# A change to a kernel

A Trainium2 kernel in Tile. Each change is traced through the code before it is run; then its result is given, and at the end why.

## The inputs

From the reference program:

~~~python
D_MODEL = 1024
BATCH = 1
SEQ = 256
DEPTH = 2
N_HEADS_MLA = 8
MLA_QK_NOPE = 64
MLA_QK_ROPE = 32
MLA_V = 64
MLA_Q_RANK = 768
MLA_KV_RANK = 256
MLA_QK = MLA_QK_NOPE + MLA_QK_ROPE
N_HEADS_SB = 8
SB_HEAD = 64
N_HEADS_MOBA = 8
MOBA_HEAD = 64
MOBA_BLOCK = 256
MOBA_TOPK = 3
MOBA_Q_CHUNK = 32
Q_BLOCK = 128
ROPE_THETA = 500000.0
PARTIAL_ROPE_DIM = MOBA_HEAD // 4
D_FF = 4 * D_MODEL
N_BRANCH = 3
EPS = 1e-6
NEG_INF = -1e30
W_MLA = N_HEADS_MLA * MLA_V
W_SB = N_HEADS_SB * SB_HEAD
W_MOBA = N_HEADS_MOBA * MOBA_HEAD
IN_SPLITS = (MLA_Q_RANK, MLA_KV_RANK, MLA_QK_ROPE, 3 * W_SB, 3 * W_MOBA, N_BRANCH * D_MODEL)
D_IN = sum(IN_SPLITS)
SPLIT_POINTS = [int(v) for v in np.cumsum(IN_SPLITS)[:-1]]
kernel_name = "hybrid_mla_stickbreak_moba_adaln"
_drawn_inputs = setup_inputs
def setup_inputs(seed: int = 0) -> dict:
    key = jax.random.key(seed)
    ks = jax.random.split(key, 24)
    f32 = jnp.float32
    def nrm(k, shape, fan_in):
        return jax.random.normal(k, shape, f32) * (fan_in ** -0.5)
    def gain(k, shape):
        return 1.0 + 0.02 * jax.random.normal(k, shape, f32)
    L = DEPTH
    return {
        "x": jax.random.normal(ks[0], (BATCH, SEQ, D_MODEL), f32),
        "c": jax.random.normal(ks[1], (BATCH, D_MODEL), f32),
        "positions": jnp.broadcast_to(jnp.arange(SEQ, dtype=jnp.int32)[None, :], (BATCH, SEQ)),
        "w_ada": nrm(ks[2], (L, D_MODEL, 6 * D_MODEL), D_MODEL),
        "b_ada": 0.02 * jax.random.normal(ks[3], (L, 6 * D_MODEL), f32),
        "norm1_g": gain(ks[4], (L, D_MODEL)),
        "norm2_g": gain(ks[5], (L, D_MODEL)),
        "w_in": nrm(ks[6], (L, D_MODEL, D_IN), D_MODEL),
        "q_norm_g": gain(ks[7], (L, MLA_Q_RANK)),
        "w_uq": nrm(ks[8], (L, MLA_Q_RANK, N_HEADS_MLA * MLA_QK), MLA_Q_RANK),
        "kv_norm_g": gain(ks[9], (L, MLA_KV_RANK)),
        "w_ukv": nrm(ks[10], (L, MLA_KV_RANK, N_HEADS_MLA * (MLA_QK_NOPE + MLA_V)), MLA_KV_RANK),
        "w_o_mla": nrm(ks[11], (L, W_MLA, D_MODEL), W_MLA),
        "w_o_sb": nrm(ks[12], (L, W_SB, D_MODEL), W_SB),
        "w_o_moba": nrm(ks[13], (L, W_MOBA, D_MODEL), W_MOBA),
        "w_out": nrm(ks[14], (L, D_MODEL, D_MODEL), D_MODEL),
        "w_ff1": nrm(ks[15], (L, D_MODEL, D_FF), D_MODEL),
        "w_ff2": nrm(ks[16], (L, D_FF, D_MODEL), D_FF),
        "final_norm_g": gain(ks[17], (D_MODEL,)),
    }
def setup_inputs(seed=0):
    import zlib
    import numpy as np
    out = dict(_drawn_inputs(seed))
    spreads = {}
    factors = {'norm1_g': 5.169, 'norm2_g': 2.8, 'q_norm_g': 8.0, 'kv_norm_g': 8.0, 'final_norm_g': 2.905}
    for name, (base, spread) in spreads.items():
        noise = np.random.default_rng([zlib.crc32(name.encode()), seed]).standard_normal(out[name].shape)
        drawn = base * np.exp(spread * noise) if base else spread * noise
        out[name] = __import__('jax').numpy.asarray(drawn.astype(out[name].dtype))
    for name, factor in factors.items():
        out[name] = (out[name] * factor).astype(out[name].dtype)
    return out
~~~

## The kernel

This version passes the check below.

~~~python
import math
from contextlib import ExitStack
import numpy as np
import concourse.bass as bass
import concourse.tile as tile
from concourse import mybir
from concourse._compat import with_exitstack
F32 = mybir.dt.float32
F32R = mybir.dt.float32r
BF = mybir.dt.bfloat16
I32 = mybir.dt.int32
AF = mybir.ActivationFunctionType
OP = mybir.AluOpType
AX = mybir.AxisListType
L = 2
D = 1024
S = 256
KT = D // 128
EPS = 1e-6
NEG = -1e30
TWO_PI = 2.0 * math.pi
PI_SAFE = 3.1415925
MAGIC = 12582912.0
C_ONE, C_INV, C_SEL = 0, 128, 130
C_E = 131
C_ID, C_RM, C_RB, C_U, C_MSM, C_MSB = 131, 259, 387, 515, 643, 771
C_W = 899
WS, WB, AHEAD = 3, 3, 2
ADA_V0, ADA_V1 = False, False
@with_exitstack
def trunk(ctx, tc, xT, cT, pos, consts, vecs, gfin, wada, win, wkpe, wuq, wukv, wo, wout, wff1, wff2, out):
    nc = tc.nc
    cpool = ctx.enter_context(tc.tile_pool(name="const", bufs=1))
    wpool = ctx.enter_context(tc.tile_pool(name="w", bufs=1))
    big = ctx.enter_context(tc.tile_pool(name="big", bufs=1))
    work = ctx.enter_context(tc.tile_pool(name="work", bufs=1))
    psum = ctx.enter_context(tc.tile_pool(name="psum", bufs=1, space=bass.MemoryType.PSUM))
    def mmps(name):
        return psum.tile([128, 2, 256], F32, name=name, tag="mm", bufs=3)
    def atps(name):
        return psum.tile([128, 2, 512], F32, name=name, tag="at", bufs=2)
    def msps(name):
        return psum.tile([128, 512], F32, name=name, tag="ms", bufs=1)
    def slot(name, dt=F32, shape=(128, 8, 256)):
        return big.tile(list(shape), dt, name=name, tag="slot", bufs=8)
    def t512(name, dt=F32):
        return work.tile([128, 2, 256], dt, name=name, tag="t512", bufs=4)
    def t768(name):
        return work.tile([128, 2, 384], F32, name=name, tag="t768", bufs=4)
    def t256(name):
        return work.tile([128, 256], F32, name=name, tag="t256", bufs=5)
    cst = cpool.tile([128, C_W], F32, name="cst")
    x = cpool.tile([128, KT, S], F32, name="x")
    ct = cpool.tile([128, KT], F32, name="ct")
    vec = cpool.tile([128, L, 72], F32, name="vec")
    gf = cpool.tile([128, KT], F32, name="gf")
    posi = work.tile([128, S], I32, name="posi", tag="t256", bufs=5)
    nc.sync.dma_start(ct, cT)
    nc.sync.dma_start(posi, bass.AP(tensor=pos.tensor, offset=pos.offset, ap=[[0, 128], [1, S]]))
    ident = cst[:, C_ID:C_ID + 128]
    rot_m = cst[:, C_RM:C_RM + 128]
    rot_b = cst[:, C_RB:C_RB + 128]
    upper = cst[:, C_U:C_U + 128]
    ones = cst[:, C_ONE:C_ONE + 128]
    msk = cpool.tile([128, 3, 128], BF, name="msk")
    ident_b, mask_sm, mask_sb = (msk[:, i, :] for i in range(3))
    neg_ones = cpool.tile([128, 128], F32, name="neg_ones")
    sel = cst[:, C_SEL:C_SEL + 1]
    def bc(ap):
        return ap[:, None, :].to_broadcast([128, 2, ap.shape[-1]])
    tab = cpool.tile([128, 4, S], F32, name="tab")
    cosm, cosb, sinm, sinb = (tab[:, i, :] for i in range(4))
    def table_angles():
        posf = t256("posf")
        nc.vector.tensor_copy(posf, posi)
        c1 = 6.28125
        c2 = np.array([TWO_PI - c1], np.float32).view(np.uint32)
        c2 = float((c2 & np.uint32(0xFFFFF000)).view(np.float32)[0])
        c3 = TWO_PI - c1 - c2
        ang = wpool.tile([128, 4, S], F32, name="ang", tag="wh", bufs=WB)
        n = wpool.tile([128, 4, S], F32, name="turns", tag="wl", bufs=WB)
        for i in range(4):
            nc.vector.tensor_scalar(ang[:, i, :], posf, cst[:, C_INV + i % 2:C_INV + i % 2 + 1], None, op0=OP.mult)
        nc.vector.tensor_scalar(n[:, 0:2, :], ang[:, 0:2, :], 1.0 / TWO_PI, 0.25, op0=OP.mult, op1=OP.add)
        nc.vector.tensor_scalar(n[:, 2:4, :], ang[:, 2:4, :], 1.0 / TWO_PI, None, op0=OP.mult)
        nc.vector.tensor_scalar(n, n, MAGIC, None, op0=OP.add)
        nc.vector.tensor_scalar(n, n, MAGIC, None, op0=OP.subtract)
        for c in (c1, c2, c3):
            nc.vector.scalar_tensor_tensor(ang, n, -c, ang, op0=OP.mult, op1=OP.add)
        nc.vector.tensor_scalar(ang[:, 0:2, :], ang[:, 0:2, :], math.pi / 2, None, op0=OP.add)
        nc.vector.tensor_scalar(ang, ang, PI_SAFE, -PI_SAFE, op0=OP.min, op1=OP.max)
        return ang
    joint = "natural_log_exp_and_others"
    tc.keep_in_program_order(nc.scalar.preload_act_table_set(joint))
    def sigmoid(dst, src, tmp):
        nc.scalar.activation(tmp, src, AF.Abs)
        nc.scalar.activation(tmp, tmp, AF.Exp, scale=-1.0)
        nc.scalar.activation(tmp, tmp, AF.Ln, bias=1.0)
        nc.vector.scalar_tensor_tensor(tmp, src, 0.0, tmp, op0=OP.min, op1=OP.subtract)
        nc.scalar.activation(dst, tmp, AF.Exp)
    csil = cpool.tile([128, KT], F32, name="csil")
    ctmp = cpool.tile([128, KT], F32, name="ctmp")
    sigmoid(csil, ct, ctmp)
    nc.vector.tensor_mul(csil, csil, ct)
    c32 = cpool.tile([128, KT, 32], F32, name="c32")
    nc.vector.tensor_copy(c32, csil[:, :, None].to_broadcast([128, KT, 32]))
    tc.no_sync_barrier()
    class Job:
        def __init__(self, src, f, parts, raw=False):
            self.src, self.f, self.parts, self.raw = src, f, parts, raw
    jobs = []
    side = []
    state = {"dma": 0, "split": 0}
    PIECES = 4
    def fetch(i):
        job = jobs[i]
        job.ws = wpool.tile([128, 2048], F32, name="ws", tag="ws", bufs=WS)
        o = 0
        for src in (job.src if isinstance(job.src, list) else [job.src]):
            n = src.shape[-1]
            nc.sync.dma_start(job.ws[:, o:o + n], src)
            o += n
            yield
    def fetch_to(i):
        while state["dma"] <= min(i, len(jobs) - 1):
            for _ in fetch(state["dma"]):
                pass
            state["dma"] += 1
    def split_piece():
        i, pc = divmod(state["split"], PIECES)
        if i >= len(jobs):
            return
        job = jobs[i]
        if job.raw:
            state["split"] += PIECES
            return
        if pc == 0:
            job.wh = wpool.tile([128, 2048], F32R, name="wh", tag="wh", bufs=WB)
            job.wl = wpool.tile([128, 2048], F32R, name="wl", tag="wl", bufs=WB)
        n = job.f // PIECES
        a = slice(pc * n, pc * n + n)
        nc.scalar.activation(job.wh[:, a], job.ws[:, a], AF.Copy)
        nc.vector.tensor_sub(job.wl[:, a], job.ws[:, a], job.wh[:, a].bitcast(F32))
        state["split"] += 1
    def split_to(i, pc):
        while state["split"] < min(PIECES * i + pc, PIECES * len(jobs)):
            split_piece()
    def pump():
        for g in list(side[:2]):
            if g[1] > 0:
                g[1] -= 1
                continue
            try:
                g[1] = next(g[0])
            except StopIteration:
                side.remove(g)
    def drain():
        while side:
            pump()
    def spawn(g):
        side.append([g, 0])
    def run(i):
        job = jobs[i]
        fetch_to(i + WS - 1)
        n = len(job.parts)
        split_to(i, PIECES)
        for j, part in enumerate(job.parts):
            split_to(i + AHEAD, PIECES * j // n + 1)
            part(*((job.ws,) if job.raw else (job.wh, job.wl)))
            split_to(i + AHEAD, PIECES * (j + 1) // n)
            pump()
    def split(dh, dl, src):
        nc.scalar.activation(dh, src, AF.Copy)
        nc.vector.tensor_sub(dl, src, dh.bitcast(F32))
    mods = [cpool.tile([128, 48], F32, name=f"mod{l}") for l in range(L)]
    ada_ws = {}
    def ada_fetch(l, chunk, halves=(0, 1)):
        for half in halves:
            t = slot("adaw")
            nc.sync.dma_start(t, wada[l, 2 * chunk + half].rearrange("p (k s) -> p k s", s=256))
            ada_ws[l, chunk, half] = t
    ada_ps = {}
    def ada_mm(l, chunk, alt=False):
        ps = mmps("adaps").rearrange("p a b -> p (a b)") if alt else msps("adaps")
        for half in range(2):
            ws = ada_ws.pop((l, chunk, half)).rearrange("p k s -> p (k s)")
            for i in range(4):
                nc.tensor.matmul(ps[32 * i:32 * i + 32, :], c32[:, 4 * half + i, :],
                                 ws[:, i * 512:(i + 1) * 512], start=half == 0, stop=half == 1,
                                 tile_position=(0, 32 * i))
        ada_ps[l, chunk] = ps
    def ada_acc(l, chunk):
        acc = work.tile([128, 512], F32, name="adaacc", tag="t512", bufs=4)
        nc.scalar.activation(acc, ada_ps[l, chunk], AF.Copy)
        ada_ps[l, chunk] = acc
    def ada_col(l, chunk, pick):
        acc = ada_ps[l, chunk]
        pc = mmps("adacol").rearrange("p a b -> p (a b)")
        for j in range(4):
            nc.tensor.matmul(pc[:, j:j + 1], acc[:, j * 128:(j + 1) * 128], pick, start=True, stop=True)
        ada_ps[l, chunk] = pc
    def ada_add(l, chunk):
        s = slice(4 * chunk, 4 * chunk + 4)
        nc.vector.tensor_add(mods[l][:, s], ada_ps.pop((l, chunk))[:, :4], vec[:, l, s])
    def ada_fin(l, chunk):
        ada_acc(l, chunk)
        ada_col(l, chunk, sel)
        ada_add(l, chunk)
    def ada_jobs(l, chunk, vec_engine):
        def part(half):
            def go(ws):
                if vec_engine:
                    if half == 0:
                        ada_ps[l, chunk] = work.tile([128, 512], F32, name="adav", tag="t512", bufs=4)
                    acc = ada_ps[l, chunk]
                    for i in range(4):
                        c = csil[:, 4 * half + i:4 * half + i + 1]
                        w = ws[:, i * 512:(i + 1) * 512]
                        if half == 0 and i == 0:
                            nc.vector.tensor_scalar(acc, w, c, None, op0=OP.mult)
                        else:
                            nc.vector.scalar_tensor_tensor(acc, w, c, acc, op0=OP.mult, op1=OP.add)
                else:
                    if half == 0:
                        ada_ps[l, chunk] = msps("adaps")
                    ps = ada_ps[l, chunk]
                    for i in range(4):
                        nc.tensor.matmul(ps[32 * i:32 * i + 32, :], c32[:, 4 * half + i, :],
                                         ws[:, i * 512:(i + 1) * 512], start=half == 0, stop=half == 1,
                                         tile_position=(0, 32 * i))
                if half == 1:
                    side.insert(0, [ada_fin_gen(l, chunk, vec_engine), 0])
            return go
        for half in range(2):
            pending.append(Job(wada[l, 2 * chunk + half], 2048, [part(half)], raw=True))
    pending = []
    every = {"n": 0, "k": 2}
    def add_job(job):
        jobs.append(job)
        every["n"] += 1
        if pending and every["n"] % every["k"] == 0:
            jobs.append(pending.pop(0))
    def flush():
        while pending:
            jobs.append(pending.pop(0))
    def ada_fin_gen(l, chunk, vec_engine):
        if not vec_engine:
            ada_acc(l, chunk)
        yield 0
        ada_col(l, chunk, ones[:, 0:1] if vec_engine else sel)
        ada_add(l, chunk)
    def col(l, sec, kt):
        return mods[l][:, sec * 8 + kt:sec * 8 + kt + 1]
    class Rms:
        def __init__(self, n, pairs):
            self.n, self.m, self.i = n, pairs, 0
        def square(self, a, b):
            sq = t512("sq")
            nc.scalar.activation(sq[:, 0, :], a, AF.Square)
            nc.scalar.activation(sq[:, 1, :], b, AF.Square)
            if self.i == 0:
                self.acc = work.tile([128, S], F32, name="sacc", tag="rr", bufs=2)
                nc.vector.tensor_add(self.acc, sq[:, 0, :], sq[:, 1, :])
            else:
                nc.vector.tensor_add(sq[:, 0, :], sq[:, 0, :], sq[:, 1, :])
                nc.vector.tensor_add(self.acc, self.acc, sq[:, 0, :])
            self.i += 1
        def sum(self):
            if self.i == self.m:
                self.ps = msps("ssum")
                nc.tensor.matmul(self.ps[:, :S], ones, self.acc, start=True, stop=True)
        def root(self):
            v = t256("v")
            nc.vector.tensor_scalar(v, self.ps[:, :S], 1.0 / self.n, EPS, op0=OP.mult, op1=OP.add)
            y = t256("y")
            nc.scalar.activation(y, v, AF.Ln)
            nc.scalar.activation(y, y, AF.Exp, scale=-0.5)
            nc.vector.tensor_mul(v, v, y)
            nc.vector.scalar_tensor_tensor(v, v, -0.5, y, op0=OP.mult, op1=OP.mult)
            r = work.tile([128, S], F32, name="rr", tag="rr", bufs=2)
            nc.vector.scalar_tensor_tensor(r, v, 1.5, y, op0=OP.add, op1=OP.mult)
            return r
    hh = cpool.tile([128, KT, S], F32R, name="hh")
    hl = cpool.tile([128, KT, S], F32R, name="hl")
    def x_pair(u):
        return x[:, 2 * u, :], x[:, 2 * u + 1, :]
    def gain(l, gofs, sc, ks=(0, KT), gs=None):
        if gs is None:
            gs = cpool.tile([128, KT], F32, name=f"gs{l}{sc}")
        a, b = ks
        nc.vector.scalar_tensor_tensor(gs[:, a:b], mods[l][:, sc * 8 + a:sc * 8 + b], 1.0,
                                       vec[:, l, gofs + a:gofs + b], op0=OP.add, op1=OP.mult)
        return gs
    def modulate(l, r, gs, sh, ks=range(KT)):
        ts = {}
        for k in list(ks) + [None]:
            if k is not None:
                ts[k] = t256("ht")
                nc.vector.scalar_tensor_tensor(ts[k], x[:, k, :], gs[:, k:k + 1], r, op0=OP.mult, op1=OP.mult)
                nc.scalar.activation(hh[:, k, :], ts[k], AF.Identity, bias=col(l, sh, k))
            if k is None or k > ks[0]:
                b = ks[-1] if k is None else k - 1
                nc.vector.scalar_tensor_tensor(hl[:, b, :], ts[b], col(l, sh, b), hh[:, b, :].bitcast(F32),
                                               op0=OP.add, op1=OP.subtract)
    def mm3(o, wh, wl, ah, al, first, last):
        nc.tensor.matmul(o, wh, ah, start=first, stop=False)
        nc.tensor.matmul(o, wh, al, start=False, stop=False)
        nc.tensor.matmul(o, wl, ah, start=False, stop=last)
    def half(ps, i, wh, wl, kts, ncol, c, ah, al):
        for k in range(kts):
            c0 = k * ncol + c
            mm3(ps[:, i, :], wh[:, c0:c0 + 128], wl[:, c0:c0 + 128], ah[:, k, :], al[:, k, :],
                k == 0, k == kts - 1)
    def job(src, f, kts, act, done, ncol=256, before=None, outer=False):
        cell = {}
        def part(j, i):
            def go(wh, wl):
                if i == 0:
                    if j == 0 and before:
                        before()
                    cell["ps"] = mmps("ps")
                ah, al = act()
                half(cell["ps"], i, wh, wl, kts, ncol, j * 256 + i * 128, ah, al)
                if i == 1:
                    done(cell["ps"], j)
            return go
        def both(wh, wl):
            ps = mmps("ps")
            ah, al = act()
            for k in range(kts):
                for i in range(2):
                    c = k * ncol + i * 128
                    for n, (w, a) in enumerate(((wh, ah), (wh, al), (wl, ah))):
                        nc.tensor.matmul(ps[:, i, :], w[:, c:c + 128], a[:, k, :],
                                         start=i == 0 and k == 0 and n == 0, stop=k == kts - 1 and n == 2,
                                         skip_group_check=True)
            done(ps, 0)
        if outer:
            add_job(Job(src, f, [both]))
            return
        add_job(Job(src, f, [part(j, i) for j in range(min(ncol, 512) // 256) for i in range(2)]))
    def v_job(src, cell, u, done=None):
        st = {}
        def part(t):
            def go(wh, wl):
                if t == 0:
                    if u == 0:
                        cell["v"] = work.tile([128, 2, 512], F32, name="v", tag="v", bufs=2)
                    st["ps"] = mmps("vps")
                ps = st["ps"]
                for k in range(KT):
                    s = slice(k * 256, k * 256 + 256)
                    mm3(ps[:, t, :], hh[:, k, t * 128:t * 128 + 128], hl[:, k, t * 128:t * 128 + 128],
                        wh[:, s], wl[:, s], k == 0, k == KT - 1)
                if t == 1:
                    nc.scalar.activation(cell["v"][:, :, u * 256:u * 256 + 256], ps, AF.Copy)
                    if done:
                        done()
            return go
        add_job(Job(src, 2048, [part(0), part(1)]))
    def v_part(ps, t, wh, wl, o, ks, first):
        for k in ks:
            s = slice(o, o + 256)
            o += 256
            for n, (a, w) in enumerate(((hh, wh), (hh, wl), (hl, wh))):
                nc.tensor.matmul(ps[:, t, :], a[:, k, t * 128:t * 128 + 128], w[:, s],
                                 start=first and t == 0 and k == ks[0] and n == 0,
                                 stop=not first and k == ks[-1] and n == 2, skip_group_check=True)
    def first_jobs(qk_done, sbv, start):
        banks = {}
        def bank(u):
            if u not in banks:
                if u < 4:
                    t = atps("first")
                    for n in range(2):
                        banks[u + n] = t[:, n, :].rearrange("p (a b) -> p a b", b=256)
                else:
                    banks[u] = mmps("first")
            return banks[u]
        def part(u, i, hi):
            def go(wh, wl):
                ps = bank(u)
                o = 1024 * (u % 2)
                ks = range(4 * hi, 4 * hi + 4)
                if u < 4:
                    for k in ks:
                        c = o + (k - 4 * hi) * 256 + i * 128
                        for n, (w, a) in enumerate(((wh, hh), (wh, hl), (wl, hh))):
                            nc.tensor.matmul(ps[:, i, :], w[:, c:c + 128], a[:, k, :],
                                             start=not hi and i == 0 and k == 0 and n == 0,
                                             stop=bool(hi) and k == KT - 1 and n == 2, skip_group_check=True)
                    if hi and i:
                        qk_done(u)(ps, 0)
                else:
                    v_part(ps, i, wh, wl, o, ks, not hi)
                    if hi and i:
                        if u == 4:
                            sbv["v"] = work.tile([128, 2, 512], F32, name="v", tag="v", bufs=2)
                        nc.scalar.activation(sbv["v"][:, :, (u - 4) * 256:(u - 3) * 256], ps, AF.Copy)
                        if u == 5:
                            start()
            return go
        for hi in range(2):
            for u in (0, 2, 4):
                jobs.append(Job([win[0, u + n][:, hi * 1024:hi * 1024 + 1024] for n in range(2)], 2048,
                                [part(u + n, i, hi) for n in range(2) for i in range(2)]))
    def av(pT, v, p, oh, ol):
        po = mmps("po")
        for h in range(2):
            d = slice(64 * h, 64 * h + 64)
            vc = slice(p * 128 + 64 * h, p * 128 + 64 * h + 64)
            nc.tensor.matmul(po[d, 0, :], v[:, 0, vc], pT[:, h, 0:256], start=True, stop=False,
                             tile_position=(0, 64 * h))
        for h in range(2):
            d = slice(64 * h, 64 * h + 64)
            vc = slice(p * 128 + 64 * h, p * 128 + 64 * h + 64)
            nc.tensor.matmul(po[d, 0, 128:256], v[:, 1, vc], pT[:, h, 256:384], start=False, stop=True,
                             tile_position=(0, 64 * h))
        split(oh[:, p, :], ol[:, p, :], po[:, 0, :])
    def masked(ps, cols, mask, stop):
        nc.tensor.matmul(ps[:, cols], ident_b, mask, start=False, stop=stop, skip_group_check=True)
    def sb_attn(qk, v, p, out):
        z = atps("z")
        for s in range(2):
            for h in range(2):
                d = slice(64 * h, 64 * h + 64)
                q, k = qk[d, 2 * p, :], qk[d, 2 * p + 1, :]
                if s == 0:
                    nc.tensor.matmul(z[:, h, 0:256], k[:, 0:128], q, start=True, stop=False, skip_group_check=True)
                else:
                    nc.tensor.matmul(z[:, h, 256:384], k[:, 128:256], q[:, 128:256], start=False, stop=False,
                                     skip_group_check=True)
        for h in range(2):
            for c in (0, 256):
                masked(z[:, h, :], slice(c, c + 128), mask_sb, True)
        l = t768("l")
        zv = z[:, :, 0:384]
        nc.scalar.activation(l, zv, AF.Abs)
        nc.scalar.activation(l, l, AF.Exp, scale=-1.0)
        nc.scalar.activation(l, l, AF.Ln, bias=1.0)
        nc.vector.scalar_tensor_tensor(l, zv, 0.0, l, op0=OP.max, op1=OP.add)
        yield 1
        for h in range(2):
            for o, w, c in ((0, upper, l[:, h, 0:256]), (128, neg_ones, l[:, h, 256:384]),
                            (256, upper, l[:, h, 256:384])):
                nc.tensor.matmul(z[:, h, o:o + c.shape[-1]], w, c, start=False, stop=True, skip_group_check=True)
        a = t768("a")
        nc.scalar.activation(a, zv, AF.Exp)
        yield 0
        av(a, v, p, *out)
    def sm_attn(qs, ks, v, p, o, scale):
        s = atps("s")
        for h in range(2):
            nc.tensor.matmul(s[:, h, 0:128], qs[h][:, 0:128], ks[h][:, 0:128], start=True, stop=False,
                             skip_group_check=True)
        for h in range(2):
            nc.tensor.matmul(s[:, h, 128:384], qs[h][:, 128:256], ks[h], start=False, stop=False,
                             skip_group_check=True)
        for h in range(2):
            for c in (0, 256):
                masked(s[:, h, :], slice(c, c + 128), mask_sm, True)
        st = work.tile([128, 12], F32, name="st", tag="st", bufs=4)
        nc.vector.tensor_reduce(st[:, 0:2], s[:, :, 0:128], axis=AX.X, op=OP.max)
        nc.vector.tensor_reduce(st[:, 2:4], s[:, :, 128:384], axis=AX.X, op=OP.max)
        nc.vector.tensor_scalar(st[:, 4:8], st[:, 0:4], -scale, None, op0=OP.mult)
        e = t768("e")
        for i, (a, b) in enumerate(((0, 128), (128, 384))):
            for h in range(2):
                c = 2 * i + h
                nc.scalar.activation(e[:, h, a:b], s[:, h, a:b], AF.Exp, scale=scale,
                                     bias=st[:, 4 + c:5 + c], accum_out=st[:, 8 + c:9 + c])
        yield 0
        nc.vector.reciprocal(st[:, 0:4], st[:, 8:12])
        for i, (a, b) in enumerate(((0, 128), (128, 384))):
            for h in range(2):
                c = 2 * i + h
                nc.vector.tensor_scalar(e[:, h, a:b], e[:, h, a:b], st[:, c:c + 1], None, op0=OP.mult)
        yield 0
        pt = atps("pt")
        for h in range(2):
            nc.tensor.transpose(pt[:, h, 0:128], e[:, h, 0:128], ident)
            nc.tensor.transpose(pt[:, h, 128:256], e[:, h, 128:256], ident)
            nc.tensor.transpose(pt[:, h, 256:384], e[:, h, 256:384], ident)
        pT = t768("pT")
        nc.scalar.activation(pT, pt[:, :, 0:384], AF.Copy)
        yield 0
        av(pT, v, p, *o)
    def otile(name):
        t = slot(name, F32R)
        return t[:, 0:4, :], t[:, 4:8, :]
    def hact():
        return hh, hl
    def rope(ps, dst, n, rot, co, si):
        raw = t512("raw")
        nc.scalar.activation(raw[:, :n, :], ps[:, :n, :], AF.Copy)
        yield 0
        rp = mmps("rp")
        nc.tensor.matmul(rp[:, :n, :], rot, raw[:, :n, :], start=True, stop=True)
        t2 = t512("t2")
        if n == 2:
            nc.vector.tensor_mul(t2, rp, bc(si))
            nc.vector.tensor_mul(raw, raw, bc(co))
        else:
            nc.vector.tensor_mul(t2[:, 0, :], rp[:, 0, :], si)
            nc.vector.tensor_mul(raw[:, 0, :], raw[:, 0, :], co)
        dst(raw, t2)
    def layer(l):
        T = {}
        mark = len(jobs)
        def sb_done(p):
            def done(ps, j):
                if p == 0:
                    T["sbqk"] = slot("sbqk")
                nc.scalar.activation(T["sbqk"][:, 2 * p, :], ps[:, 0, :], AF.Copy, scale=0.125)
                nc.vector.tensor_copy(T["sbqk"][:, 2 * p + 1, :], ps[:, 1, :])
            return done
        sbv, mbv = {}, {}
        def start_sb():
            T["osb"] = otile("osb")
            for p in range(4):
                spawn(sb_attn(T["sbqk"], sbv["v"], p, T["osb"]))
        if l == 0:
            first_jobs(sb_done, sbv, start_sb)
        else:
            for p in range(4):
                job(win[l, p], 2048, KT, hact, sb_done(p), outer=p == 0)
            v_job(win[l, 4], sbv, 0)
            v_job(win[l, 5], sbv, 1, start_sb)
        def mb_done(p):
            def done(ps, j):
                if p == 0:
                    T["mbqk"] = slot("mbqk")
                def fin(raw, t2):
                    nc.vector.tensor_add(T["mbqk"][:, 2 * p:2 * p + 2, :], raw, t2)
                side.insert(0, [rope(ps, fin, 2, rot_b, cosb, sinb), 0])
            return done
        if l == 0:
            for c in range(4, 10):
                ada_jobs(0, c, ADA_V0)
        else:
            for c in (8, 9):
                ada_jobs(1, c, ADA_V1)
        for p in range(4):
            job(win[l, 6 + p], 2048, KT, hact, mb_done(p))
        def start_mb():
            T["omb"] = otile("omb")
            for p in range(4):
                qs = [T["mbqk"][64 * h:64 * h + 64, 2 * p, :] for h in range(2)]
                ks = [T["mbqk"][64 * h:64 * h + 64, 2 * p + 1, :] for h in range(2)]
                spawn(sm_attn(qs, ks, mbv["v"], p, T["omb"], 0.125))
        v_job(win[l, 10], mbv, 0)
        v_job(win[l, 11], mbv, 1, start_mb)
        def lat_norm(k0, n, gofs):
            lat, lh, ll = T["lat"], T["lh"], T["ll"]
            q = Rms(n * 128, n // 2)
            for u in range(n // 2):
                q.square(lat[:, k0 + 2 * u, :], lat[:, k0 + 2 * u + 1, :])
                yield 0
                q.sum()
            r = q.root()
            yield 0
            for k in range(n):
                t = t256("lt")
                nc.vector.scalar_tensor_tensor(t, lat[:, k0 + k, :], vec[:, l, gofs + k:gofs + k + 1], r,
                                               op0=OP.mult, op1=OP.mult)
                split(lh[:, k0 + k, :], ll[:, k0 + k, :], t)
                if k % 2:
                    yield 0
        def lat_done(u):
            def done(ps, j):
                if u == 0:
                    T["lat"] = slot("lat")
                    T["lh"] = slot("lath", F32R)
                    T["ll"] = slot("latl", F32R)
                nc.scalar.activation(T["lat"][:, 2 * u:2 * u + 2, :], ps, AF.Copy)
                if u == 0:
                    side.insert(0, [lat_norm(0, 2, 70), 0])
                if u == 3:
                    side.insert(0, [lat_norm(2, 6, 64), 0])
            return done
        for u in range(4):
            job(win[l, 12 + u], 2048, KT, hact, lat_done(u))
        def gate_done(b, u):
            def done(ps, j):
                if u == 0:
                    T["g", b] = slot("gate")
                sigmoid(T["g", b][:, 2 * u:2 * u + 2, :], ps, t512("gtmp"))
            return done
        def gates(b):
            for u in range(4):
                job(win[l, 16 + 4 * b + u], 2048, KT, hact, gate_done(b, u))
        def oproj(b, key, mode):
            def done(u2):
                def d(ps, j):
                    if mode == 0 and u2 == 0 and j == 0:
                        T["m"] = slot("merged")
                    if mode == 2 and u2 == 0 and j == 0:
                        T["mh"], T["ml"] = slot("mh", F32R), slot("ml", F32R)
                    m, g = T["m"], T["g", b]
                    s = slice(4 * u2 + 2 * j, 4 * u2 + 2 * j + 2)
                    if mode == 0:
                        nc.vector.tensor_mul(m[:, s, :], g[:, s, :], ps)
                    else:
                        t = t512("otmp")
                        nc.vector.tensor_mul(t, g[:, s, :], ps)
                        nc.vector.tensor_add(m[:, s, :], m[:, s, :], t)
                    if mode == 2:
                        split(T["mh"][:, s, :], T["ml"][:, s, :], m[:, s, :])
                return d
            for u2 in range(2):
                job(wo[l, b, u2], 2048, 4, lambda: T[key], done(u2), ncol=512,
                    before=(drain if mode == 2 and u2 == 0 else None))
        cell = {}
        def kpe(wh, wl):
            T["km"] = slot("km")
            ps = mmps("kpe")
            half(ps, 0, wh, wl, KT, 128, 0, hh, hl)
            def fin(raw, t2):
                nc.vector.tensor_add(raw[:, 0, :], raw[:, 0, :], t2[:, 0, :])
                nc.vector.tensor_copy(T["km"][64:96, :, :], raw[64:96, 0:1, :].to_broadcast([32, 8, 256]))
            side.insert(0, [rope(ps, fin, 1, rot_m, cosm, sinm), 0])
        add_job(Job(wkpe[l], 1024, [kpe]))
        gates(1)
        nope_done = lambda key: lambda u: lambda ps, j: [
            nc.scalar.activation(T[key][0:64, 4 * (u + j) + 2 * i + h, :], ps[64 * h:64 * h + 64, i, :], AF.Copy)
            for i in range(2) for h in range(2)]
        kv = []
        def ukv(j, i):
            def go(wh, wl):
                if i == 0:
                    cell["kn"] = mmps("kn")
                half(cell["kn"], i, wh, wl, 2, 1024, j * 256 + i * 128, T["lh"], T["ll"])
                if i == 1:
                    nope_done("km")(0)(cell["kn"], j)
            return go
        def mla_v(t):
            def go(wh, wl):
                if t == 0:
                    cell["mv"] = work.tile([128, 2, 512], F32, name="mv", tag="v", bufs=2)
                ps = mmps("mvps")
                for k in range(2):
                    s = slice(k * 1024 + 512, k * 1024 + 1024)
                    mm3(ps, T["lh"][:, k, t * 128:t * 128 + 128], T["ll"][:, k, t * 128:t * 128 + 128],
                        wh[:, s], wl[:, s], k == 0, k == 1)
                nc.scalar.activation(cell["mv"][:, t, :], ps.rearrange("p a b -> p (a b)"), AF.Copy)
            return go
        add_job(Job(wukv[l], 2048, [ukv(0, 0), ukv(0, 1), ukv(1, 0), ukv(1, 1), mla_v(0), mla_v(1)]))
        def qlat():
            return T["lh"][:, 2:8, :], T["ll"][:, 2:8, :]
        def qpe_done(ps, j):
            T["qm"] = slot("qm")
            def fin(raw, t2):
                nc.vector.tensor_add(raw, raw, t2)
                for i in range(2):
                    for h in range(4):
                        nc.vector.tensor_copy(T["qm"][64:96, 4 * i + h, :], raw[32 * h:32 * h + 32, i, :])
            side.insert(0, [rope(ps, fin, 2, rot_m, cosm, sinm), 0])
        def start_mla():
            T["omla"] = otile("omla")
            for p in range(4):
                qs = [T["qm"][0:96, 2 * p + h, :] for h in range(2)]
                ks = [T["km"][0:96, 2 * p + h, :] for h in range(2)]
                spawn(sm_attn(qs, ks, cell["mv"], p, T["omla"], 1.0 / math.sqrt(96.0)))
        def qn_done(u):
            def done(ps, j):
                nope_done("qm")(u)(ps, j)
                if u == 1:
                    start_mla()
            return done
        job(wuq[l, 0], 1536, 6, qlat, qpe_done)
        for u in range(2):
            job(wuq[l, 1 + u], 1536, 6, qlat, qn_done(u))
        oproj(1, "osb", 0)
        gates(2)
        oproj(2, "omb", 1)
        gates(0)
        oproj(0, "omla", 2)
        rms = {}
        def x_update(u, ps, sec):
            for i in range(2):
                k = 2 * u + i
                nc.vector.scalar_tensor_tensor(x[:, k, :], ps[:, i, :], col(l, sec, k), x[:, k, :],
                                               op0=OP.mult, op1=OP.add)
            if u == 0:
                rms["q"] = Rms(D, 4)
            rms["q"].square(*x_pair(u))
        def x_done(u, ps, sec):
            if u == 3:
                rms["last"] = lambda: x_update(u, ps, sec)
            else:
                x_update(u, ps, sec)
        def wout_done(u):
            return lambda ps, j: x_done(u, ps, 2)
        def mact():
            return T["mh"], T["ml"]
        for u in range(4):
            job(wout[l, u], 2048, KT, mact, wout_done(u))
        fill1 = [(1, 0), (1, 1)] if l == 0 else [(1, 10), (1, 11)]
        fill2 = [(1, 4), (1, 5)] if l == 0 else []
        flush()
        def prefetch(fills, at):
            for n, (f, h) in enumerate((f, h) for f in fills for h in range(2)):
                hook(len(jobs) - at + n, (lambda f, h: lambda: ada_fetch(*f, halves=(h,)))(f, h))
        prefetch(fill1, 5)
        def seam(fs, then):
            def go():
                drain()
                tc.no_sync_barrier()
                with tc.manual_schedule():
                    gs = gain(l, 56, 4) if then == 2 else gain(l + 1, 48, 1) if then == 1 else None
                    for n, f in enumerate(fs):
                        ada_mm(*f, alt=n > 0)
                    rms["last"]()
                    rms["q"].sum()
                    if fs:
                        ada_acc(*fs[0])
                        ada_col(*fs[0], sel)
                    r = rms["q"].root()
                    for f in fs[1:]:
                        ada_acc(*f)
                        ada_col(*f, sel)
                    if then == 2:
                        modulate(l, r, gs, 3)
                    elif then == 1:
                        modulate(l + 1, r, gs, 0)
                    else:
                        for u in range(4):
                            o = t512("out")
                            for i in range(2):
                                k = 2 * u + i
                                nc.vector.scalar_tensor_tensor(o[:, i, :], x[:, k, :], gf[:, k:k + 1], r,
                                                               op0=OP.mult, op1=OP.mult)
                            nc.sync.dma_start(out[:, 2 * u:2 * u + 2, :], o)
                    for f in fs:
                        ada_add(*f)
                tc.no_sync_barrier()
            return go
        ff = {}
        def f1_done(g, u):
            def done(ps, j):
                if u == 0:
                    ff["h"], ff["l"] = slot("fh", F32R), slot("fl", F32R)
                r = t512("rl")
                nc.scalar.activation(r, ps, AF.Relu)
                s = slice(2 * u, 2 * u + 2)
                nc.scalar.activation(ff["h"][:, s, :], r, AF.Square)
                nc.vector.tensor_mul(r, r, r)
                nc.vector.tensor_sub(ff["l"][:, s, :], r, ff["h"][:, s, :].bitcast(F32))
            return done
        def f2(g, u, i):
            def go(wh, wl):
                if g == 0 and u == 0 and i == 0:
                    ff["acc"] = [atps(f"ff{n}") for n in range(2)]
                if u == 0 and i == 0:
                    ff["cur"] = ff["nh"], ff["nl"]
                fh, fl = ff["cur"]
                o = ff["acc"][u // 2][:, u % 2, i * 256:i * 256 + 256]
                for k in range(KT):
                    c0 = k * 256 + i * 128
                    st = g == 0 and k == 0 and i == 0
                    en = g == 3 and k == KT - 1
                    nc.tensor.matmul(o, wh[:, c0:c0 + 128], fh[:, k, :], start=st, stop=False, skip_group_check=True)
                    nc.tensor.matmul(o, wh[:, c0:c0 + 128], fl[:, k, :], start=False, stop=False,
                                     skip_group_check=True)
                    nc.tensor.matmul(o, wl[:, c0:c0 + 128], fh[:, k, :], start=False, stop=en, skip_group_check=True)
                if g == 3 and i == 1:
                    x_done(u, ff["acc"][u // 2][:, u % 2, :].rearrange("p (a b) -> p a b", b=256), 5)
            return go
        def ff1(g):
            for u in range(4):
                job(wff1[l, 4 * g + u], 2048, KT, hact, f1_done(g, u), outer=g == 0 and u == 0)
        def ff2(g):
            for u in range(4):
                add_job(Job(wff2[l, 4 * g + u], 2048, [f2(g, u, 0), f2(g, u, 1)]))
        hook(len(jobs), seam(fill1, 2))
        if l == 0:
            for l2, c in ((0, 10), (0, 11), (1, 2), (1, 3), (1, 6), (1, 7)):
                ada_jobs(l2, c, True)
        ff1(0)
        def latch():
            ff["nh"], ff["nl"] = ff["h"], ff["l"]
        hook(len(jobs), latch)
        ff1(1)
        ff2(0)
        hook(len(jobs), latch)
        ff1(2)
        ff2(1)
        hook(len(jobs), latch)
        ff1(3)
        ff2(2)
        hook(len(jobs), latch)
        prefetch(fill2, 4)
        ff2(3)
        flush()
        hook(len(jobs), seam(fill2, 1 if l + 1 < L else 0))
    hooks = {}
    def hook(i, f):
        hooks.setdefault(i, []).append(f)
    for l in range(L):
        layer(l)
    with tc.manual_schedule():
        nc.sync.dma_start(cst[:, :C_E], consts[:, :C_E])
        ada_fetch(0, 2)
        nc.sync.dma_start(vec, vecs)
        nc.sync.dma_start(x, xT)
        ada_fetch(0, 0)
        fetch_to(1)
        ada_fetch(0, 3)
        third = fetch(2)
        state["dma"] = 3
        next(third)
        ada_fetch(0, 1)
        next(third)
        fetch_to(3)
        nc.sync.dma_start(cst[:, C_E:], consts[:, C_E:])
        nc.sync.dma_start(gf, gfin)
        nc.gpsimd.memset(neg_ones, -1.0)
        for i, c in enumerate((C_ID, C_MSM, C_MSB)):
            nc.gpsimd.tensor_copy(msk[:, i, :], cst[:, c:c + 128])
        ang = table_angles()
        ada_mm(0, 2)
        ada_fin(0, 2)
        q = Rms(D, 4)
        for u in range(4):
            q.square(*x_pair(u))
        q.sum()
        r = q.root()
        ada_mm(0, 0)
        ada_fin(0, 0)
        gs0 = gain(0, 48, 1, (0, 4))
        split_to(0, PIECES // 2)
        modulate(0, r, gs0, 0, range(4))
        split_to(2, 0)
        nc.scalar.activation(tab, ang, AF.Sin)
        nc.scalar.preload_act_table_set(joint)
        for i in range(2):
            for part in jobs[i].parts:
                part(jobs[i].wh, jobs[i].wl)
        split_to(2, PIECES // 2)
        ada_mm(0, 3)
        for part in jobs[2].parts[:2]:
            part(jobs[2].wh, jobs[2].wl)
        ada_fin(0, 3)
        ada_mm(0, 1)
        ada_fin(0, 1)
        gain(0, 48, 1, (4, 8), gs0)
        split_to(2, PIECES)
        for part in jobs[2].parts[2:]:
            part(jobs[2].wh, jobs[2].wl)
        modulate(0, r, gs0, 0, range(4, 8))
    tc.no_sync_barrier()
    for i in range(3, len(jobs)):
        for f in hooks.get(i, []):
            f()
        run(i)
    for f in hooks.get(len(jobs), []):
        f()
def constants():
    f = np.float32
    c = np.zeros((128, C_W), f)
    p = np.arange(128)
    c[:, C_ID:C_ID + 128] = np.eye(128, dtype=f)
    for base, group, half in ((C_RM, 32, 16), (C_RB, 64, 8)):
        for g0 in range(0, 128, group):
            for i in range(half):
                c[g0 + half + i, base + g0 + i] = -1.0
                c[g0 + i, base + g0 + half + i] = 1.0
    c[:, C_U:C_U + 128] = np.where(p[:, None] >= p[None, :], -1.0, 0.0)
    c[:, C_ONE:C_ONE + 128] = 1.0
    q = p[:, None]
    k = p[None, :]
    c[:, C_MSM:C_MSM + 128] = np.where(k <= q, 0.0, NEG)
    c[:, C_MSB:C_MSB + 128] = np.where(q < k, 0.0, NEG)
    theta = f(500000.0)
    inv_m = theta ** (-np.arange(0, 32, 2, dtype=f) / f(32))
    inv_b = theta ** (-np.arange(0, 16, 2, dtype=f) / f(16))
    c[:, C_INV] = inv_m[p % 16]
    c[:, C_INV + 1] = np.where(p % 64 < 16, inv_b[p % 8], f(0))
    c[[0, 32, 64, 96], C_SEL] = 1.0
    return c
def pack(w, cols, kt=None):
    k, n = w.shape[-2:]
    w = w.reshape(w.shape[:-2] + (k // 128, 128, n // cols, cols))
    ax = list(range(w.ndim - 4))
    b = w.ndim - 4
    w = w.transpose(ax + [b + 2, b + 1, b, b + 3])
    return np.ascontiguousarray(w.reshape(w.shape[:-2] + (-1,)))
def columns(v):
    v = v.reshape(v.shape[:-1] + (-1, 128))
    return np.swapaxes(v, -1, -2)
def layout(i):
    a = {k: np.asarray(v) for k, v in i.items()}
    d = {}
    d["xT"] = np.ascontiguousarray(a["x"][0].T.reshape(KT, 128, S).transpose(1, 0, 2))
    d["cT"] = np.ascontiguousarray(columns(a["c"][0]))
    d["pos"] = np.ascontiguousarray(a["positions"])
    d["consts"] = constants()
    vec = np.concatenate([columns(a[n]) for n in ("b_ada", "norm1_g", "norm2_g", "q_norm_g", "kv_norm_g")], axis=-1)
    d["vecs"] = np.ascontiguousarray(vec.transpose(1, 0, 2))
    d["gfin"] = np.ascontiguousarray(columns(a["final_norm_g"]))
    w = pack(a["w_ada"], 512)
    d["wada"] = np.ascontiguousarray(
        w.reshape(L, 12, 128, 2, 2048).transpose(0, 1, 3, 2, 4).reshape(L, 24, 128, 2048))
    w = a["w_in"]
    ql, ckv, kpe, sb, mb, gt = np.split(w, [768, 1024, 1056, 2592, 4128], axis=-1)
    def heads(t):
        q, k, v = np.split(t, 3, axis=-1)
        qk = np.stack([q.reshape(L, D, 4, 128), k.reshape(L, D, 4, 128)], axis=3).reshape(L, D, 1024)
        return np.concatenate([qk, v], axis=-1)
    d["win"] = pack(np.concatenate([heads(sb), heads(mb), ckv, ql, gt], axis=-1), 256)
    d["wkpe"] = pack(np.concatenate([kpe] * 4, axis=-1), 128)[:, 0]
    uq = a["w_uq"].reshape(L, 768, 8, 96)
    d["wuq"] = pack(np.concatenate([uq[..., 64:].reshape(L, 768, 256), uq[..., :64].reshape(L, 768, 512)],
                                   axis=-1), 256)
    ukv = a["w_ukv"].reshape(L, 256, 8, 128)
    d["wukv"] = pack(np.concatenate([ukv[..., :64].reshape(L, 256, 512), ukv[..., 64:].reshape(L, 256, 512)],
                                    axis=-1), 1024)[:, 0]
    d["wo"] = pack(np.stack([a["w_o_mla"], a["w_o_sb"], a["w_o_moba"]], axis=1), 512)
    d["wout"] = pack(a["w_out"], 256)
    d["wff1"] = pack(a["w_ff1"], 256)
    w = a["w_ff2"].reshape(L, 4, 1024, 1024)
    d["wff2"] = np.ascontiguousarray(pack(w, 256).reshape(L, 16, 128, 2048))
    return d
NAMES = ["xT", "cT", "pos", "consts", "vecs", "gfin", "wada", "win", "wkpe", "wuq", "wukv", "wo", "wout",
         "wff1", "wff2"]
def kernel(**inputs):
    import concourse.bacc as bacc
    from concourse.bass_utils import run_bass_kernel_spmd
    d = layout(inputs)
    nc = bacc.Bacc("TRN2", target_bir_lowering=False, num_devices=1)
    args = [nc.dram_tensor(n, d[n].shape, mybir.dt.from_np(d[n].dtype), kind="ExternalInput").ap() for n in NAMES]
    o = nc.dram_tensor("outT", (128, KT, S), F32, kind="ExternalOutput").ap()
    with tile.TileContext(nc) as tc:
        trunk(tc, *args, o)
    r = run_bass_kernel_spmd(nc, [{n: d[n] for n in NAMES}], core_ids=[0])
    y = np.asarray(r.results[0]["outT"])
    return np.ascontiguousarray(y.transpose(1, 0, 2).reshape(D, S).T)[None]
~~~

## The check

Each version is built for the chip and then run in the instruction-level simulator with its race detector on. The run must end, and the outputs must be finite and agree with the reference within bounds. A version can fail by a data race, a semaphore race, a deadlock, NaN or inf, wrong values, a read of memory that it has not written, or a refusal by the build. The simulator fills memory that was never written with NaN and refuses most reads of bytes that still belong to an earlier tile. Tile gives a tile its slot at its first write; tiles of one tag take their slots in the order in which the code first writes them, while other ready work may be reordered; a deadlock over slots is found when the kernel is built. The race detector takes semaphore waits and drains, with what follows from them, as order. Queue order serves between TensorE's matmuls and transposes, except in the row-tile case below; on another engine it does not order a compute instruction's write after an earlier compute instruction's read, whatever the distance. It also counts as data races, when nothing orders them, two engines on one PSUM bank and 32-partition quadrant, reads included; two matmuls from different row tiles of one tiling mode into one bank and quadrant; and two Pool instructions in which different Q7 cores both read or both write the same 16 partitions, the cores being counted from each operand's start partition. A wait on an engine's compute instruction covers its earlier compute instructions. Most reads of SBUF or PSUM bytes last written under another tensor's name are refused, padding included.

## Change 1, to the kernel above

~~~diff
--- before.py
+++ after.py
@@ -26,6 +26,7 @@
 C_ID, C_RM, C_RB, C_U, C_MSM, C_MSB = 131, 259, 387, 515, 643, 771
 C_W = 899
 WS, WB, AHEAD = 3, 3, 2
+WARM = 14, 4, 2, 4, 3
 ADA_V0, ADA_V1 = False, False
 @with_exitstack
 def trunk(ctx, tc, xT, cT, pos, consts, vecs, gfin, wada, win, wkpe, wuq, wukv, wo, wout, wff1, wff2, out):
@@ -180,22 +181,23 @@
             nc.sync.dma_start(t, wada[l, 2 * chunk + half].rearrange("p (k s) -> p k s", s=256))
             ada_ws[l, chunk, half] = t
     ada_ps = {}
-    def ada_mm(l, chunk, alt=False):
-        ps = mmps("adaps").rearrange("p a b -> p (a b)") if alt else msps("adaps")
-        for half in range(2):
+    def ada_mm(l, chunk, alt=False, halves=(0, 1)):
+        if 0 in halves:
+            ada_ps[l, chunk] = mmps("adaps").rearrange("p a b -> p (a b)") if alt else msps("adaps")
+        ps = ada_ps[l, chunk]
+        for half in halves:
             ws = ada_ws.pop((l, chunk, half)).rearrange("p k s -> p (k s)")
             for i in range(4):
                 nc.tensor.matmul(ps[32 * i:32 * i + 32, :], c32[:, 4 * half + i, :],
                                  ws[:, i * 512:(i + 1) * 512], start=half == 0, stop=half == 1,
                                  tile_position=(0, 32 * i))
-        ada_ps[l, chunk] = ps
     def ada_acc(l, chunk):
         acc = work.tile([128, 512], F32, name="adaacc", tag="t512", bufs=4)
         nc.scalar.activation(acc, ada_ps[l, chunk], AF.Copy)
         ada_ps[l, chunk] = acc
-    def ada_col(l, chunk, pick):
+    def ada_col(l, chunk, pick, own=False):
         acc = ada_ps[l, chunk]
-        pc = mmps("adacol").rearrange("p a b -> p (a b)")
+        pc = msps("adacol") if own else mmps("adacol").rearrange("p a b -> p (a b)")
         for j in range(4):
             nc.tensor.matmul(pc[:, j:j + 1], acc[:, j * 128:(j + 1) * 128], pick, start=True, stop=True)
         ada_ps[l, chunk] = pc
@@ -400,10 +402,19 @@
                         if u == 5:
                             start()
             return go
+        def across(wh, wl):
+            for k in range(4):
+                for u in range(2):
+                    for i in range(2):
+                        c = 1024 * u + k * 256 + i * 128
+                        for n, (w, a) in enumerate(((wh, hh), (wh, hl), (wl, hh))):
+                            nc.tensor.matmul(bank(u)[:, i, :], w[:, c:c + 128], a[:, k, :],
+                                             start=i == 0 and k == 0 and n == 0, stop=False, skip_group_check=True)
         for hi in range(2):
             for u in (0, 2, 4):
                 jobs.append(Job([win[0, u + n][:, hi * 1024:hi * 1024 + 1024] for n in range(2)], 2048,
                                 [part(u + n, i, hi) for n in range(2) for i in range(2)]))
+        jobs[0].parts.append(across)
     def av(pT, v, p, oh, ol):
         po = mmps("po")
         for h in range(2):
@@ -817,35 +828,55 @@
         nc.gpsimd.memset(neg_ones, -1.0)
         for i, c in enumerate((C_ID, C_MSM, C_MSB)):
             nc.gpsimd.tensor_copy(msk[:, i, :], cst[:, c:c + 128])
+        wsrc = wpool.tile([128, 512], BF, name="wsrc", tag="wl", bufs=WB)
+        nc.gpsimd.memset(wsrc, 0.0)
+        wps = mmps("warm").rearrange("p a b -> p (a b)")
+        def warm(n):
+            for _ in range(n):
+                nc.tensor.matmul(wps, wsrc[:, :128], wsrc, start=True, stop=True)
         ang = table_angles()
-        ada_mm(0, 2)
-        ada_fin(0, 2)
+        warm(WARM[0])
+        ada_mm(0, 2, halves=(0,))
+        warm(WARM[1])
+        ada_mm(0, 2, halves=(1,))
+        ada_acc(0, 2)
+        ada_col(0, 2, sel)
+        warm(WARM[2])
         q = Rms(D, 4)
         for u in range(4):
             q.square(*x_pair(u))
+        ada_add(0, 2)
+        ada_mm(0, 0, alt=True, halves=(0,))
+        warm(WARM[3])
         q.sum()
+        warm(WARM[4])
         r = q.root()
-        ada_mm(0, 0)
-        ada_fin(0, 0)
+        ada_mm(0, 0, halves=(1,))
+        ada_acc(0, 0)
+        ada_col(0, 0, sel, own=True)
+        ada_add(0, 0)
         gs0 = gain(0, 48, 1, (0, 4))
-        split_to(0, PIECES // 2)
+        split_to(0, PIECES)
         modulate(0, r, gs0, 0, range(4))
         split_to(2, 0)
         nc.scalar.activation(tab, ang, AF.Sin)
         nc.scalar.preload_act_table_set(joint)
-        for i in range(2):
-            for part in jobs[i].parts:
-                part(jobs[i].wh, jobs[i].wl)
-        split_to(2, PIECES // 2)
+        jobs[0].parts[4](jobs[0].wh, jobs[0].wl)
+        for part in jobs[1].parts[:4]:
+            part(jobs[1].wh, jobs[1].wl)
+        split_to(2, PIECES)
         ada_mm(0, 3)
+        ada_mm(0, 1, alt=True)
+        ada_acc(0, 3)
+        ada_acc(0, 1)
         for part in jobs[2].parts[:2]:
             part(jobs[2].wh, jobs[2].wl)
-        ada_fin(0, 3)
-        ada_mm(0, 1)
-        ada_fin(0, 1)
+        ada_col(0, 3, sel)
+        ada_add(0, 3)
+        ada_col(0, 1, sel)
+        ada_add(0, 1)
         gain(0, 48, 1, (4, 8), gs0)
-        split_to(2, PIECES)
-        for part in jobs[2].parts[2:]:
+        for part in jobs[2].parts[2:4]:
             part(jobs[2].wh, jobs[2].wl)
         modulate(0, r, gs0, 0, range(4, 8))
     tc.no_sync_barrier()
~~~

### Trace

1. Hunks in order.
- `WARM = 14, 4, 2, 4, 3`: counts of dummy matmuls.
- `ada_mm` gains `halves`; the PSUM tile (tag "mm" if `alt`, else "ms") is made only with half 0 and kept in `ada_ps`.
- `ada_col` gains `own`, which puts `pc` on tag "ms" instead of "mm".
- `across`: 48 matmuls into `bank(0)`, `bank(1)` (tag "at"), appended as `jobs[0].parts[4]`.
- Prologue: new `wsrc` (bf16 [128, 512], tag "wl", bufs 3), `wps` (tag "mm", bufs 3), five `warm` calls. The ada chunks 2, 0, 3, 1 are reordered, chunks 0 and 1 move to "mm", the splits are widened, and `across` replaces parts 0 to 3 of job 0.

2. Defaults. Calls in `seam` use `halves=(0, 1)` and `own=False`: same tile, same eight matmuls as before.

3. Legality of `warm`. `lhsT` is `wsrc[:, :128]`, `rhs` is `wsrc`, both bf16 in SBUF. The output is [128, 512] fp32, 2048 bytes, one bank, which is the limit that the Trainium skill, PSUM — Partial Sum Buffer, gives for one matmul. `nc.gpsimd.memset(wsrc, 0.0)` writes all of `wsrc` under its own name, in SBUF, before the first read. `wps` is never read. The Pool neighbours write `msk` and `neg_ones`, other tensors. No space grows: `wsrc` is 1 KiB in an 8 KiB slot, and PSUM stays 3 + 4 + 1 = 8 banks.

4. Tag "wl", three slots. First writes in order: `wsrc`, `turns`, `wl` of jobs 0, 1, 2.
- `wsrc` takes slot 1, `turns` slot 2, `wl0` slot 3.
- `wl1` (in `split_to(2, 0)`) needs a release. `turns` is last read in `table_angles`; `wsrc` is last read in `warm(WARM[4])`. Both precede `split_to(0, PIECES)`, and neither depends on a split.
- `wl2` takes the other of the two freed slots.
The waits for a release in this tag close no cycle here.

5. Tag "wh": `ang`, `wh0`, `wh1` fill it. `wh2` in `split_to(2, PIECES)` needs `ang`, released by `nc.scalar.activation(tab, ang, AF.Sin)`, which stands earlier on ScalarE. `split_to(2, 0)` runs the counter to 8, `split_to(2, PIECES)` to 12, so job 2 is fully split before its parts. `split_to(0, PIECES)` gives counter 4: all 2048 columns of job 0, which `across` needs (largest `c` = 1024 + 768 + 128 = 1920, to 2048).

6. Tag "ms", one slot, first part.
- adaps(2): half 0 with `start`, four warm matmuls, half 1. The warm `start=True` clears bits only in the bank of `wps`, a different live tile, so the open group survives. Each `i` writes its own quadrant. `ada_acc(0, 2)` releases it.
- `ssum` in `q.sum()`: chunk 0 is now on "mm" (`alt=True`), so the slot is free. It is read by the first line of `root`.
- adacol(0) with `own=True`: follows that read, released by `ada_add(0, 0)`.
- adaps(3): follows, released by `ada_acc(0, 3)`.
Each release stands before the next first write.

7. Tag "mm", three slots, counted at each first write.
- `wps` (1 live), adacol(2) (2 live), `ada_add(0, 2)` releases it.
- adaps(0): with `wps`, 2 live. `wps` ends at `warm(WARM[4])`, adaps(0) at `ada_acc(0, 0)`.
- adaps(1): 1 live, released at `ada_acc(0, 1)`.
- Does job 2 fill the tag? Job 2 is `hi=0, u=4`; its parts are (4,0), (4,1), (5,0), (5,1). `parts[:2]` creates `banks[4]`, held until job 5.
- adacol(3): `banks[4]` plus one, released by `ada_add(0, 3)`. adacol(1): same, released by `ada_add(0, 1)`.
- `parts[2:4]` creates `banks[5]`: 2 live.
The count never passes 3, so no slot deadlock.

8. Open group in `banks[4]`. `ada_col(0, 3)` and `ada_col(0, 1)` use `start=True` in their own tiles, which occupy other banks. Inside `pc`, four `start=True` matmuls clear bits and not data; columns 0 to 3 are each written once and `ada_add` reads `[:, :4]`.

9. `across` against parts (0,0), (0,1), (1,0), (1,1) with `hi=0`. Old column: `o + k*256 + i*128` with `o = 1024*(u % 2)`; new: `1024*u + k*256 + i*128`, equal for u = 0, 1. Source layout: `win[0, 0][:, 0:1024]` then `win[0, 1][:, 0:1024]`, matching.
- k=0, u=0, i=0, n=0: `start`, clears bank(0) on four quadrants, writes columns 0:256. n=1, 2 add.
- k=0, u=0, i=1, n=0: no `start`, columns 256:512, bits clear, overwrites. The PSUM page names this idiom: `first_mm` only on the first matmul in the bank, disjoint columns.
- k=0, u=1, i=0, n=0: `start` in `t[:, 1, :]`, byte 2048 of the [128, 2, 512] tile, the next bank; bank(0) keeps its bits.
- k=1 to 3: all add. Last: k=3, u=1, i=1, c=1920.
`stop=False` throughout equals the old value for `hi=0`. Job 3 continues these banks. `run` starts at index 3, so the fifth part of job 0 is called once and parts 0 to 3 never. `hh`, `hl` for k 0 to 3 come from `modulate(..., range(4))`.

10. Tag "at": `bank(0)` makes the tile for banks 0, 1; job 1 makes the one for 2, 3. Two of two, as before.

11. Tag "t512", four slots: adaacc(2) is released by `ada_col(0, 2)`; four `sq` tiles are each released by their adds; adaacc(0) follows. adaacc(3) and adaacc(1) are now live together, 2 of 4.

12. Reads of `mods[0]`. Chunk c writes columns 4c:4c+4. `gain(0, 48, 1, (0, 4))` reads 8:12, chunk 2, added before. `modulate` k 0 to 3 reads 0:4, chunk 0, added before. The second `gain` reads 12:16 (chunk 3) and the second `modulate` 4:8 (chunk 1); both adds precede. `ada_ws.pop` takes each (chunk, half) once; eight "adaw" tiles fill eight "slot" slots, unchanged.

13. Tag "ws". `fetch_to(3)` needs `ws0` released by the split of job 0, and the DMA of `cst[:, C_E:]` stands behind it. Does that split wait on anything behind? It follows `ada_add(0, 0)` on VectorE, which follows the warm matmuls on TensorE, which need the memset of `wsrc`. That memset is written after three Pool copies that read `cst[:, c:c + 128]` for `C_ID`, `C_MSM`, `C_MSB`, all at or above `C_E` = 131.

14. Is job 3 fetched in the prologue? `fetch_to(1)` fetches jobs 0, 1; `fetch(2)` job 2; `state["dma"] = 3`; `fetch_to(3)` fetches job 3, the fourth "ws" tile with `WS` = 3. Its first DMA waits for `ws0`. The chain in written order:
- SP: `ws3` DMA waits for the split of job 0; the `cst[:, C_E:]` DMA is queued behind it.
- Pool: copies to `msk` wait for that `cst` DMA; the memset of `wsrc` is behind them. The Trainium skill, PSUM — Partial Sum Buffer, states that the GpSimd queue is strict FIFO and that matmuls start in program order.
- TensorE: `warm(14)` waits for `wsrc`; `ada_mm(0, 2)` is behind.
- ScalarE: `ada_acc(0, 2)` waits for it; the split's `wh` copies are behind.
- The split releases `ws0`, which closes the cycle.
In the old code nothing before the split waited on Pool: `C_ONE`, `C_INV`, `C_SEL` lie below `C_E`, and `msk` is first read in attention. The new memset adds that edge.

15. Weighing. The cycle holds if `tc.manual_schedule()` keeps the written order per engine; its definition is not printed, and a scheduler free to hoist the memset would break the cycle. The code orders its prologue by hand inside that block, which points to kept order. All other places closed. The forecast is a deadlock, SP to Pool to TensorE to ScalarE and back through the "ws" slot, found at build.

Verdict before the run: it deadlocks (chance of passing: 22 in 100).

### Result

The version deadlocked.

~~~text
DeadlockException: Deadlock detected!
Tile ws_127 (needed by I-128, InstDMACopy from kernel.py::122) is waiting for a slot of tag 'ws' (without tag= or offset=, a tile's tag is its name) of pool 'w' (bufs=3); all of that tag's slots are held by ws_110, ws_113, ws_120.
If the tiles on a line above must be live at the same time, raise bufs= for their tag or give some of them another tag.
  line 964, in kernel: with tile.TileContext(nc) as tc:
~~~

## Trying a fix

Step 14 found this cycle. `ws_127` is job 3's fetch; `ws_110`, `ws_113` and `ws_120` fit jobs 0 to 2. The repair can remove the edge from `cst[:, C_E:]` to the warm matmuls: the memset needs no DMA, so it can go ahead of the `msk` copies on Pool.

~~~diff
--- before.py
+++ after.py
@@ -826,9 +826,9 @@
         nc.sync.dma_start(cst[:, C_E:], consts[:, C_E:])
         nc.sync.dma_start(gf, gfin)
+        wsrc = wpool.tile([128, 512], BF, name="wsrc", tag="wl", bufs=WB)
+        nc.gpsimd.memset(wsrc, 0.0)
         nc.gpsimd.memset(neg_ones, -1.0)
         for i, c in enumerate((C_ID, C_MSM, C_MSB)):
             nc.gpsimd.tensor_copy(msk[:, i, :], cst[:, c:c + 128])
-        wsrc = wpool.tile([128, 512], BF, name="wsrc", tag="wl", bufs=WB)
-        nc.gpsimd.memset(wsrc, 0.0)
         wps = mmps("warm").rearrange("p a b -> p (a b)")
         def warm(n):
~~~

The memset of `wsrc` now stands first on Pool and waits for nothing, so the warm matmuls, `ada_acc(0, 2)` and the split of job 0 can run and free `ws0`. Then `ws3` and the `cst` tail load. The first-write order of tag "wl" stays `wsrc`, `turns`, `wl0`, and no space grows. The remaining risk is a fault hidden so far, such as in the open groups of the reordered ada chunks; the counts of "mm" and "ms" leave little room for one. Chance of passing: 88 in 100.

The patched version passed the check.

The run confirms that the fault is gone and that no second fault shows in the check; the patched version was not run on a chip. The patch cures the fault for the check. The memset waits for no DMA in its new place, and no part of the change is given up: the `msk` copies still wait for `cst[:, C_E:]`, now behind the memset.

## Why change 1 failed

The rule: a tile takes its slot at its first write and waits there for a release, and work queued behind a waiting instruction in kept order waits too, as step 14 takes it from the queue order of Pool and TensorE. `fetch_to(3)` and the late `cst` DMA also stand in the original kernel, where nothing ahead of the split of job 0 waited on Pool.

On a chip. The build stops while the instructions are being ordered, so no program exists and nothing reaches a chip.

The trace in hindsight. The forecast was right. Step 14 decided it, after step 13 raised the question. One clause of step 4 is false for this version: it says that neither last read depends on a split, but `warm(WARM[4])` needs the memset of `wsrc`, which waits for the split of job 0 through the chain of step 14. Step 15 rested on the unprinted definition of `tc.manual_schedule()`; the deadlock, and its removal by placing the memset ahead of the other Pool work, settle that the memset was not hoisted over the copies. The message names the waiting tile and the three holders but not the rest of the chain, which comes from the code. The patched version keeps the lines checked in steps 3 to 12, apart from the memset's place, and passed the check with them.

To carry over. When a change adds a producer to a hand-ordered prologue and early work comes to depend on it, check what stands ahead of it on its engine's queue. Follow those instructions back to any write that waits for a tile's slot, or to work queued behind such a write, and check whether the release of that slot depends on the early work.
